# MLP first matmul, seven-product pairs: how the three PSUM accumulators X, Y and Z share the two "pj" banks

A Trainium2 kernel in Tile, reviewed for correctness before it was run.

## The reference

~~~python
import math
import jax, jax.numpy as jnp
from jax import lax
import numpy as np
D_MODEL = 1024
BATCH = 1
SEQ = 512
DEPTH = 2
N_MIXERS = 2
CHUNK = 64
A_HEADS = 8
A_DK = 128
A_DV = 128
A_CONV = 5
A_W = A_HEADS * A_DK
A_VW = A_HEADS * A_DV
A_CONV_CH = 2 * A_W + A_VW
A_IN = 2 * A_W + 2 * A_VW + 4 * A_HEADS
B_HEADS = 4
B_DK = 128
B_DV = 256
B_RANK = 16
B_TAU = 16.0
B_KW = B_HEADS * B_DK
B_VW = B_HEADS * B_DV
B_IN = 2 * B_KW + 2 * B_VW + 2 * B_RANK
D_FF = 4 * D_MODEL
DEEPNORM_ALPHA = (2 * DEPTH) ** 0.25
DEEPNORM_BETA = (8 * DEPTH) ** -0.25
LN_EPS = 1e-5
RMS_EPS = 1e-6
N_A_LAYERS = (DEPTH + 1) // 2
N_B_LAYERS = DEPTH // 2
kernel_name = "hybrid_gdn_gla_deepnorm_encoder"
F32 = jnp.float32
def _layernorm(x, g, b):
    xf = x.astype(F32)
    mu = jnp.mean(xf, axis=-1, keepdims=True)
    xc = xf - mu
    var = jnp.mean(xc * xc, axis=-1, keepdims=True)
    return (xc * lax.rsqrt(var + LN_EPS) * g.astype(F32) + b.astype(F32)).astype(x.dtype)
def _rmsnorm(x, g):
    return x * lax.rsqrt(jnp.mean(x * x, axis=-1, keepdims=True) + RMS_EPS) * g.astype(F32)
def _l2norm(x):
    return x * lax.rsqrt(jnp.sum(x * x, axis=-1, keepdims=True) + 1e-6)
def _flip(t):
    return jnp.flip(t, axis=2)
def _depthwise_conv(u, w):
    k = w.shape[0]
    return lax.conv_general_dilated(
        u, w[:, None, :], window_strides=(1,), padding=[(k // 2, k // 2)],
        dimension_numbers=("NWC", "WIO", "NWC"), feature_group_count=u.shape[-1])
def _gated_delta_chunked(q, k, v, beta, g):
    bn, h, s, dk = q.shape
    dv = v.shape[-1]
    n = s // CHUNK
    q = q.reshape(bn, h, n, CHUNK, dk)
    k = k.reshape(bn, h, n, CHUNK, dk)
    v = v.reshape(bn, h, n, CHUNK, dv)
    beta = beta.reshape(bn, h, n, CHUNK)
    gc = jnp.cumsum(g.reshape(bn, h, n, CHUNK), axis=-1)
    causal = jnp.tril(jnp.ones((CHUNK, CHUNK), bool))
    strict = jnp.tril(jnp.ones((CHUNK, CHUNK), bool), -1)
    decay_mat = jnp.exp(jnp.where(causal, gc[..., :, None] - gc[..., None, :], -jnp.inf))
    kb = k * beta[..., None]
    a_mat = jnp.where(strict, jnp.einsum('bhncd,bhnsd->bhncs', kb, k) * decay_mat, 0.0)
    lhs = a_mat + jnp.eye(CHUNK, dtype=F32)
    rhs = jnp.concatenate([v * beta[..., None], kb * jnp.exp(gc)[..., None]], axis=-1)
    sol = lax.linalg.triangular_solve(lhs, rhs, left_side=True, lower=True, unit_diagonal=True)
    u, w = sol[..., :dv], sol[..., dv:]
    qk = jnp.einsum('bhncd,bhnsd->bhncs', q, k) * decay_mat
    q_dec = q * jnp.exp(gc)[..., None]
    k_dec = k * jnp.exp(gc[..., -1:] - gc)[..., None]
    g_last = jnp.exp(gc[..., -1])
    xs = tuple(jnp.moveaxis(t, 2, 0) for t in (qk, q_dec, k_dec, u, w, g_last))
    def step(state, inp):
        qk_c, qd_c, kd_c, u_c, w_c, gl_c = inp
        v_new = u_c - jnp.einsum('bhcd,bhde->bhce', w_c, state)
        o = jnp.einsum('bhcd,bhde->bhce', qd_c, state) + jnp.einsum('bhcs,bhse->bhce', qk_c, v_new)
        state = state * gl_c[..., None, None] + jnp.einsum('bhcd,bhce->bhde', kd_c, v_new)
        return state, o
    s0 = jnp.zeros((bn, h, dk, dv), F32)
    _, o = lax.scan(step, s0, xs)
    return jnp.moveaxis(o, 0, 2).reshape(bn, h, s, dv)
def _gla_chunked(q, k, v, log_a):
    bn, h, s, dk = q.shape
    dv = v.shape[-1]
    n = s // CHUNK
    def to_chunks(t):
        return jnp.moveaxis(t.reshape(bn, h, n, CHUNK, t.shape[-1]), 2, 0)
    qc, kc, vc = to_chunks(q), to_chunks(k), to_chunks(v)
    bc = jnp.cumsum(to_chunks(log_a), axis=3)
    causal = jnp.tril(jnp.ones((CHUNK, CHUNK), bool))[:, :, None]
    def step(state, inp):
        q_c, k_c, v_c, b_c = inp
        dec = jnp.exp(jnp.where(causal, b_c[:, :, :, None, :] - b_c[:, :, None, :, :], -jnp.inf))
        scores = jnp.einsum('bhid,bhjd,bhijd->bhij', q_c, k_c, dec)
        o = jnp.einsum('bhid,bhde->bhie', q_c * jnp.exp(b_c), state) + jnp.einsum('bhij,bhje->bhie', scores, v_c)
        b_last = b_c[:, :, -1:, :]
        state = jnp.exp(b_last[:, :, 0, :])[..., None] * state + jnp.einsum(
            'bhjd,bhje->bhde', k_c * jnp.exp(b_last - b_c), v_c)
        return state, o
    s0 = jnp.zeros((bn, h, dk, dv), F32)
    _, o = lax.scan(step, s0, (qc, kc, vc, bc))
    return jnp.moveaxis(o, 0, 2).reshape(bn, h, s, dv)
def _mixer_gdn(h, w_in, conv_w, a_log, dt_bias, norm_g, w_out):
    bn, s, _ = h.shape
    proj = jnp.matmul(h, w_in).astype(F32)
    qkv = jax.nn.silu(_depthwise_conv(proj[..., :A_CONV_CH], conv_w.astype(F32)))
    z = proj[..., A_CONV_CH:A_CONV_CH + A_VW]
    ba = proj[..., A_CONV_CH + A_VW:].reshape(bn, s, 2, 2, A_HEADS)
    def heads(t, d):
        return t.reshape(bn, s, A_HEADS, d).transpose(0, 2, 1, 3)
    q = _l2norm(heads(qkv[..., :A_W], A_DK)) * (A_DK ** -0.5)
    k = _l2norm(heads(qkv[..., A_W:2 * A_W], A_DK))
    v = heads(qkv[..., 2 * A_W:], A_DV)
    beta = jax.nn.sigmoid(ba[:, :, 0]).transpose(2, 0, 3, 1)
    g = (-jnp.exp(a_log.astype(F32)) * jax.nn.softplus(ba[:, :, 1] + dt_bias.astype(F32))).transpose(2, 0, 3, 1)
    o_f = _gated_delta_chunked(q, k, v, beta[0], g[0])
    o_b = _flip(_gated_delta_chunked(_flip(q), _flip(k), _flip(v), _flip(beta[1]), _flip(g[1])))
    o = (o_f + o_b).transpose(0, 2, 1, 3)
    o = _rmsnorm(o, norm_g) * jax.nn.silu(z.reshape(bn, s, A_HEADS, A_DV))
    return jnp.matmul(o.reshape(bn, s, A_VW).astype(w_out.dtype), w_out)
def _mixer_gla(h, w_in, gate_w2, gate_b, norm_g, w_out):
    bn, s, _ = h.shape
    proj = jnp.matmul(h, w_in).astype(F32)
    def heads(t, d):
        return t.reshape(bn, s, B_HEADS, d).transpose(0, 2, 1, 3)
    q = heads(proj[..., :B_KW], B_DK) * (B_DK ** -0.5)
    k = heads(proj[..., B_KW:2 * B_KW], B_DK)
    v = heads(proj[..., 2 * B_KW:2 * B_KW + B_VW], B_DV)
    r = proj[..., 2 * B_KW + B_VW:2 * B_KW + 2 * B_VW]
    gl = proj[..., 2 * B_KW + 2 * B_VW:].reshape(bn, s, 2, B_RANK)
    gate_logit = jnp.einsum('bsnr,nrk->nbsk', gl, gate_w2.astype(F32)) + gate_b.astype(F32)[:, None, None, :]
    log_a = (jax.nn.log_sigmoid(gate_logit) / B_TAU).reshape(2, bn, s, B_HEADS, B_DK).transpose(0, 1, 3, 2, 4)
    o_f = _gla_chunked(q, k, v, log_a[0])
    o_b = _flip(_gla_chunked(_flip(q), _flip(k), _flip(v), _flip(log_a[1])))
    o = (o_f + o_b).transpose(0, 2, 1, 3)
    o = _rmsnorm(o, norm_g) * jax.nn.silu(r.reshape(bn, s, B_HEADS, B_DV))
    return jnp.matmul(o.reshape(bn, s, B_VW).astype(w_out.dtype), w_out)
def _sq_relu_mlp(h, w1, w2):
    a = jax.nn.relu(jnp.matmul(h, w1))
    return jnp.matmul(a * a, w2)
def setup_inputs(seed: int = 0) -> dict:
    key = jax.random.key(seed)
    ks = jax.random.split(key, 20)
    nrm = jax.random.normal
    x = nrm(ks[0], (BATCH, SEQ, D_MODEL), F32)
    a_w_in = nrm(ks[1], (N_A_LAYERS, D_MODEL, A_IN), F32) * D_MODEL ** -0.5
    a_conv = nrm(ks[2], (N_A_LAYERS, A_CONV, A_CONV_CH), F32) * A_CONV ** -0.5
    a_alog = jnp.log(jax.random.uniform(ks[3], (N_A_LAYERS, 2, A_HEADS), F32, 1.0, 16.0))
    dt = jnp.exp(jax.random.uniform(ks[4], (N_A_LAYERS, 2, A_HEADS), F32, math.log(1e-3), math.log(1e-1)))
    a_dt_bias = dt + jnp.log(-jnp.expm1(-dt))
    a_norm_g = 1.0 + 0.02 * nrm(ks[5], (N_A_LAYERS, A_DV), F32)
    a_w_out = nrm(ks[6], (N_A_LAYERS, A_VW, D_MODEL), F32) * (A_VW ** -0.5 * DEEPNORM_BETA)
    b_w_in = nrm(ks[7], (N_B_LAYERS, D_MODEL, B_IN), F32) * D_MODEL ** -0.5
    b_gate_w2 = nrm(ks[8], (N_B_LAYERS, 2, B_RANK, B_KW), F32) * B_RANK ** -0.5
    b_gate_b = 0.1 * nrm(ks[9], (N_B_LAYERS, 2, B_KW), F32)
    b_norm_g = 1.0 + 0.02 * nrm(ks[10], (N_B_LAYERS, B_DV), F32)
    b_w_out = nrm(ks[11], (N_B_LAYERS, B_VW, D_MODEL), F32) * (B_VW ** -0.5 * DEEPNORM_BETA)
    ln1_g = 1.0 + 0.02 * nrm(ks[12], (DEPTH, D_MODEL), F32)
    ln1_b = 0.02 * nrm(ks[13], (DEPTH, D_MODEL), F32)
    mlp_w1 = nrm(ks[14], (DEPTH, D_MODEL, D_FF), F32) * D_MODEL ** -0.5
    mlp_w2 = nrm(ks[15], (DEPTH, D_FF, D_MODEL), F32) * (D_FF ** -0.5 * DEEPNORM_BETA)
    ln2_g = 1.0 + 0.02 * nrm(ks[16], (DEPTH, D_MODEL), F32)
    ln2_b = 0.02 * nrm(ks[17], (DEPTH, D_MODEL), F32)
    return {"x": x, "a_w_in": a_w_in, "a_conv": a_conv, "a_alog": a_alog, "a_dt_bias": a_dt_bias,
            "a_norm_g": a_norm_g, "a_w_out": a_w_out, "b_w_in": b_w_in, "b_gate_w2": b_gate_w2,
            "b_gate_b": b_gate_b, "b_norm_g": b_norm_g, "b_w_out": b_w_out, "ln1_g": ln1_g,
            "ln1_b": ln1_b, "mlp_w1": mlp_w1, "mlp_w2": mlp_w2, "ln2_g": ln2_g, "ln2_b": ln2_b}
def reference(x, a_w_in, a_conv, a_alog, a_dt_bias, a_norm_g, a_w_out, b_w_in, b_gate_w2,
              b_gate_b, b_norm_g, b_w_out, ln1_g, ln1_b, mlp_w1, mlp_w2, ln2_g, ln2_b):
    for i in range(DEPTH):
        j = i // N_MIXERS
        if i % N_MIXERS == 0:
            m = _mixer_gdn(x, a_w_in[j], a_conv[j], a_alog[j], a_dt_bias[j], a_norm_g[j], a_w_out[j])
        else:
            m = _mixer_gla(x, b_w_in[j], b_gate_w2[j], b_gate_b[j], b_norm_g[j], b_w_out[j])
        x = _layernorm(DEEPNORM_ALPHA * x + m.astype(x.dtype), ln1_g[i], ln1_b[i])
        x = _layernorm(DEEPNORM_ALPHA * x + _sq_relu_mlp(x, mlp_w1[i], mlp_w2[i]).astype(x.dtype), ln2_g[i], ln2_b[i])
    return x
_drawn_inputs = setup_inputs
def setup_inputs(seed=0):
    import zlib
    import numpy as np
    out = dict(_drawn_inputs(seed))
    spreads = {}
    factors = {'a_norm_g': 8.0, 'b_gate_b': 6.308, 'b_norm_g': 8.0}
    for name, (base, spread) in spreads.items():
        noise = np.random.default_rng([zlib.crc32(name.encode()), seed]).standard_normal(out[name].shape)
        drawn = base * np.exp(spread * noise) if base else spread * noise
        out[name] = __import__('jax').numpy.asarray(drawn.astype(out[name].dtype))
    for name, factor in factors.items():
        out[name] = (out[name] * factor).astype(out[name].dtype)
    return out
~~~

## The kernel before

This version passed the check below.

Parts that the change does not touch are left out, as marked.

~~~python
import contextlib
import math
import numpy as np
import concourse.bass as bass
from concourse import mybir
from concourse.masks import make_identity
F32 = mybir.dt.float32
F32R = mybir.dt.float32r
BF16 = mybir.dt.bfloat16
F16 = mybir.dt.float16
AF = mybir.ActivationFunctionType
ALU = mybir.AluOpType
AX = mybir.AxisListType
PSUM = bass.MemoryType.PSUM
P = 128
S = 512
D = 1024
KT = D // P
NT = S // P
FF = 4096
ALPHA = 4.0 ** 0.25
LN_EPS = 1e-5
RMS_EPS = 1e-6
class Ctx:
    def __init__(self, tc, nc, pools):
# ... lines 26 to 28 left out
        self.ident = self.const.tile([P, P], F32, name="ident")
        make_identity(nc_, self.ident[:, :])
        self.bias = {}
        for i, v in enumerate((LN_EPS, RMS_EPS, -0.5 * math.log(P), 1.0 / D, -1.0 / D)):
            self.bias[v] = self.const.tile([P, 1], F32, name=f"bias{i}")
# ... lines 34 to 36 left out
        for pool, n in ((self.const, 24), (self.small, 8)):
            nc.vector.memset(pool.tile([P, n], F32, name="room", bufs=1), 0.0)
# ... lines 39 to 47 left out
    def in_order(self, engine):
# ... lines 49 to 53 left out
        for i in list(traced[start:]):
            if i.engine == engine:
                if prev is not None:
                    self.tc.add_manual_dep(
# ... lines 58 to 61 left out
    def banks(self, **bufs):
        with contextlib.ExitStack() as es:
            self.psum = {tag: es.enter_context(self.tc.tile_pool(name="ps" + tag, bufs=n, space=PSUM))
                         for tag, n in bufs.items()}
            yield
    def bank(self, shape, dt, name, tag):
        return self.psum[tag].tile(list(shape), dt, name=name, tag=tag)
    def wtile(self, name, shape, at=0):
        t = self.whl.tile([P, D + 32], F32R, name=name, tag=name)
        return t[:, at // 4:at // 4 + math.prod(shape[1:])].rearrange("p (a b) -> p a b", b=shape[-1])
    def split(self, src, shape, pool=None, by_dma=False, at=0):
# ... lines 73 to 75 left out
        else:
            pool, hi, lo, bufs = pool
            if pool:
                hi = pool.tile(shape, F32R, name=hi, tag=hi, bufs=bufs)
                lo = pool.tile(shape, F32R, name=lo, tag=lo, bufs=bufs)
# ... lines 81 to 87 left out
    def wcols(self, w, c0, n=P, pool=None, late=(), by_dma=False, at=0):
        st = self.wst.tile([P, KT, n], F32, name="wst", tag="wst")
# ... lines 90 to 94 left out
    def wrows(self, w, r0, c0, pool=None):
        st = self.wst.tile([P, 2, 512], F32, name="wst", tag="wst")
        self.dma(st, w[r0 // (2 * P), c0 // 512])
        return self.split(st, [P, 2, 512], pool)
    def mm3(self, ps, ah, al, bh, bl, start, stop, **kw):
# ... lines 100 to 102 left out
        self.last_mm = mm(ps, al, bh, start=False, stop=stop, **kw)
    def proj_cm(self, w, c0, tag, n=P, name="pj", parts=None):
        wh, wl = parts or self.wcols(w, c0, n)
        ps = self.bank([P, S], F32, name=name, tag=tag)
# ... lines 107 to 140 left out
    def new_x(self):
        self.xth = self.big.tile([P, KT, S], F32R, name="xth", tag="xth")
        self.xtl = self.big.tile([P, KT, S], F32R, name="xtl", tag="xtl")
# ... lines 144 to 155 left out
    def rsqrt(self, out, x, n, eps, times=None):
        nc = self.nc
        y = self.small.tile([P, n], F32, name="rsy", tag="rsy")
        t = self.small.tile([P, n], F32, name="rst", tag="rst")
# ... lines 160 to 164 left out
        if times is not None:
            yt = self.small.tile([P, n], F32, name="rsv", tag="rsv")
# ... lines 167 to 177 left out
    def layernorm(self, z, out, par, last=False, sums=None):
        nc = self.nc
        st = self.small.tile([P, 2, 6], F32, name="bst", tag="bst")
        mv = self.small.tile([P, 2], F32, name="bmv", tag="bmv")
        rstd = self.small.tile([P, 1], F32, name="rstd", tag="rstd")
        if sums:
            sums, junk = sums
            sq = self.small.tile([P, 2], F32, name="lnq", tag="lnq")
# ... lines 186 to 207 left out
    def norm_halves(self, z, par, s, vs, order, by_dma=None):
        nc = self.nc
        V, A = nc.vector, nc.scalar
        mv = self.small.tile([P, 2], F32, name="bmv", tag="bmv")
        tv = self.small.tile([P, 2], F32, name="lnt", tag="lnt")
        rstd = self.small.tile([P, 1], F32, name="rstd", tag="rstd")
# ... lines 214 to 227 left out
    def new_xt(self):
        self.xt = [self.big.tile([P, D], F32, name=f"xt{t}", tag=f"xt{t}") for t in range(NT)]
# ... lines 230 to 256 left out
    def out_last(self, w, ks, lhs, z, tags, par, homes=None, xtags=("tp",), ahead=None, in_ps=True):
# ... lines 258 to 262 left out
        if not in_ps:
            sums = [self.small.tile([P, 2], F32, name="lns", tag="lns") for t in range(NT)]
            stats = [[self.small.tile([P, 2], F32, name=f"lnv{q}", tag=f"lnv{q}") for q in range(2)] for t in range(NT)]
# ... lines 266 to 280 left out
                    self.layernorm([pss[t, 0], pss[t, 1]], self.xh(t), par)
                else:
                    self.norm_halves(z[t], par, sums[t], stats[t], (0, 1))
                if t < NT - 2:
                    self.xpose(t, self.xt[t], xtags)
        with self.tc.issue_after(self.normed[1].ins):
            self.xpose(NT - 2, self.xt[NT - 2], xtags)
        self.xpose(NT - 1, self.xt[NT - 1], xtags)
def mlp(c, w1, w2, g, b, out=None, extra=None, room=0):
    tc, nc = c.tc, c.nc
    V, A, T = nc.vector, nc.scalar, nc.tensor
    G = 4
    GF = FF // G // P
    HF = GF // 2
    HT = S // 2
    with c.banks(pj=2, X=2, Y=2, Z=2), tc.tile_pool(name="mlp", bufs=2) as pool:
        touched = set()
        blocks = {}
        parts = {}
        RING = {"ah": ("ah", "al", 2), "w2": ("w2h", "w2l", 3), "raw": ("w2r", "w2r", 8)}
        def ring(name):
            return (pool, *RING[name])
        def gap(n):
            if n:
                V.memset(pool.tile([P, n // 4], F32, name="gap", tag=f"gap{n}", bufs=1), 0.0)
        gap(room)
        def act(ps, h):
            A.activation(h, ps, AF.Relu)
            A.activation(h, h, AF.Square)
        def raw():
            return pool.tile([P, 2, 512], F32, name="w2r", tag="w2r", bufs=8)
        def load(gi, i, j, where=None):
            for q in range(2):
                blocks[i, j, q] = t = where.tile([P, 2, 512], F32, name="wst", tag="wst") if where else raw()
                c.dma(t, w2[(gi * GF + i * HF) // 2 + q, j])
        def split(i, homes=None, first=None):
            i_, j_ = {1: (0, 0), 2: (1, 0), 3: (1, 1), 4: (1, 0), 5: (0, 0), 6: (0, 0), 7: (0, 1)}[i]
            if homes is True:
                parts[i] = [c.split(blocks[i_, j_, q], [P, 2, 512], None if q else ring("w2"), at=32) for q in range(2)]
            else:
                parts[i] = [c.split(blocks[i_, j_, q], [P, 2, 512], homes if homes and q else first or ring("w2"), bool(homes) and (i == 7 or i == 4 and q == 0))
                            for q in range(2)]
            if homes:
                for x, y in {1: (((0, 0), (0, 1)), ((0, 1), (1, 1))), 5: (((0, 0), (1, 1)),), 2: (((1, 0), (0, 0)),)}.get(i, ()):
                    plus(x, y, i > 1 or y == (1, 1))
                return
            sums = {1: ((0, 0), (0, 1)), 2: ((0, 1), (1, 1)), 5: ((0, 0), (1, 1)), 6: ((1, 0), (0, 0))}
            if i in sums:
                plus(*sums[i], True)
        def plus(a, b, by_dma):
            for q in range(2):
                if by_dma:
                    nc.gpsimd.dma_start(blocks[a + (q,)], blocks[b + (q,)], accum_op=ALU.add)
                else:
                    V.tensor_tensor(blocks[a + (q,)], blocks[a + (q,)], blocks[b + (q,)], ALU.add)
        def new_h():
            return [pool.tile([P, HF, S], F32, name="h", tag="h", bufs=3) for _ in range(2)]
        def x_blocks(xa):
            lh, rh = slice(0, HT), slice(HT, S)
            k0, k1 = slice(0, KT // 2), slice(KT // 2, KT)
            def parts_of(k, t):
                return c.xth[:, k, t], c.xtl[:, k, t]
            def whole(k, t):
                f = raw().rearrange("p a (b t) -> p (a b) t", t=HT)
                hi, lo = parts_of(k, t)
                V.tensor_tensor(f, hi.bitcast(F32), lo.bitcast(F32), ALU.add)
                return f
            with tc.issue_after(c.last_lo.ins):
                f11, f12, f21, f22 = whole(k0, lh), whole(k1, lh), whole(k0, rh), whole(k1, rh)
            yield
            V.tensor_tensor(f22, f22, f21, ALU.subtract)
            V.tensor_tensor(f21, f11, f21, ALU.subtract)
            V.scalar_tensor_tensor(f11, f22, -1.0, f11, ALU.mult, ALU.subtract)
            V.scalar_tensor_tensor(f12, f12, -1.0, f11, ALU.mult, ALU.subtract)
            yield
            xa.update({1: parts_of(k0, lh), 2: parts_of(k1, lh), 4: parts_of(k1, rh)})
            gap(96)
            for i, f in ((5, f22), (6, f11), (7, f21), (3, f12)):
                xa[i] = c.split(f, [P, KT // 2, HT], pool=(pool, f"xh{i}", f"xl{i}", 1))
            yield
        class Pair:
            def __init__(self, gi, p):
                self.gi, self.p = gi, p
                self.t = []
                for j in range(2):
                    t = c.wst.tile([P, KT, P], F32, name="wst", tag="wst")
                    c.dma(t, w1[gi * GF + 2 * p + j])
                    self.t.append(t)
            def prepare(self):
                (t0, t1), h = self.t, KT // 2
                plus = lambda a, b: V.tensor_tensor(a, a, b, ALU.add)
                w12 = c.split(t0, [P, KT, P], at=64)
                plus(t0[:, :h, :], t1[:, :h, :])
                plus(t1[:, :h, :], t1[:, h:, :])
                plus(t0[:, h:, :], t0[:, :h, :])
                w5 = [c.wtile(n, [P, KT, P], 64) for n in ("wh", "wl")]
                A.copy(w5[0][:, :h, :], t0[:, :h, :])
                V.tensor_tensor(w5[1][:, :h, :], t0[:, :h, :], w5[0][:, :h, :].bitcast(F32), ALU.subtract)
                plus(t0[:, :h, :], t1[:, h:, :])
                plus(t0[:, h:, :], t1[:, h:, :])
                lo, hi = slice(0, h), slice(h, KT)
                self.w = {1: (w12, lo), 2: (w12, hi), 5: (w5, lo)}
            def late(self, j, products):
                w = c.split(self.t[j], [P, KT, P], at=64)
                self.w.update({products[0]: (w, slice(0, KT // 2)), products[1]: (w, slice(KT // 2, KT))})
            def mm(self, ps, i, new=True):
                (wh, wl), sl = self.w[i]
                wh, wl = wh[:, sl, :], wl[:, sl, :]
                xh, xl = xa[i]
                for k in range(KT // 2):
                    c.mm3(ps, wh[:, k, :], wl[:, k, :], xh[:, k, :], xl[:, k, :], new and k == 0, k == KT // 2 - 1,
                          skip_group_check=True)
            def products(self, h):
                f = 2 * self.p
                h0, h1 = [h[f // HF][:, (f + j) % HF, :] for j in range(2)]
                l, r = slice(0, HT), slice(HT, S)
                x, yz = c.bank([P, 2, HT], F32, name="fx", tag="pj"), c.bank([P, 2, HT], F32, name="fyz", tag="pj")
                X, Z, Y = x[:, 0, :], yz[:, 0, :], yz[:, 1, :]
                self.mm(X, 1)
                A.copy(h0[:, l], X)
                yield
                self.mm(Z, 2)
                with tc.high_priority(offset=200):
                    V.tensor_tensor(h0[:, l], h0[:, l], Z, ALU.add)
                yield
                self.mm(X, 6, False)
                A.copy(h1[:, l], X)
                yield
                self.mm(Y, 5, False)
                A.copy(h1[:, r], Y)
                yield
                self.mm(X, 7, False)
                with tc.high_priority(offset=200):
                    V.tensor_tensor(h1[:, r], h1[:, r], X, ALU.add)
                yield
                self.mm(Y, 3, False)
                with tc.high_priority(offset=200):
                    V.tensor_tensor(h1[:, l], h1[:, l], Y, ALU.add)
                A.activation(h1, h1, AF.Relu, scale=-1.0)
                A.activation(h1, h1, AF.Square)
                yield
                self.mm(X, 4, False)
                A.activation(h0[:, l], h0[:, l], AF.Relu)
                A.activation(h0[:, r], X, AF.Relu)
                A.activation(h0, h0, AF.Square)
                yield
        def feature(gi, f, h, parts=None):
            act(c.proj_cm(w1, (gi * GF + f) * P, "pj", parts=parts), h[f // HF][:, f % HF, :])
        def pair(src, where="ah"):
            return c.split(src, [P, HF, HT], pool=ring(where))
        def add(t, hf, ps, op=ALU.add):
            xs = c.xh(t)[hf]
            if (t, hf) not in touched:
                touched.add((t, hf))
                V.scalar_tensor_tensor(xs, xs, ALPHA, ps, ALU.mult, op)
            else:
                V.tensor_tensor(xs, xs, ps, op)
        def quarters(h):
            return [h[j][:, :, HT * i:HT * i + HT] for i in range(2) for j in range(2)]
        def banks(tag):
            return [c.bank([P, 512], F32, name="p" + tag, tag=tag) for _ in range(2)]
        def chunks(bk, a, i, new, by_tile=False, behind=None):
            if i not in parts:
                split(i)
            ws = parts.pop(i)
            order = [(q, j) for j in range(2) for q in range(2)] if by_tile else [(q, j) for q in range(2) for j in range(2)]
            for q, j in order:
                wh, wl = ws[q]
                sl = slice(j * P, (j + 1) * P)
                for k in (2 * q, 2 * q + 1):
                    c.mm3(bk[j], a[0][:, k, sl], a[1][:, k, sl], wh[:, k % 2, :], wl[:, k % 2, :],
                          new and k == 0, k == HF - 1, skip_group_check=True)
                if behind and j != q:
                    behind()
                yield
        def product(*args):
            for _ in chunks(*args):
                pass
        def second(gi, h, a):
            a11, a12, a21, a22 = quarters(h)
            tags = "ZX" if gi + 2 == G else "XZ"
            X, Y, Z = banks(tags[0]), banks("Y"), None
            load(gi, 1, 0)
            def upto(i):
                if i == 5:
                    V.tensor_tensor(a21, a22, a21, ALU.subtract)
                elif i == 6:
                    V.scalar_tensor_tensor(a11, a21, -1.0, a11, ALU.mult, ALU.subtract)
                elif i == 7:
                    V.scalar_tensor_tensor(a21, a11, -1.0, a22, ALU.mult, ALU.subtract)
                elif i == 3:
                    V.scalar_tensor_tensor(a12, a12, -1.0, a11, ALU.mult, ALU.subtract)
                b = pair({2: a12, 5: a21, 6: a11, 7: a21, 3: a12, 4: a22}[i])
                split(i)
                return b
            steps = ((1, 2, 0, 0, ALU.add, None), (2, 5, 0, 0, ALU.add, None), (5, 6, 2, 1, ALU.subtract, None),
                     (6, 7, 0, 1, ALU.subtract, (0, 0)), (7, 3, 2, 1, ALU.subtract, (0, 1)),
                     (3, 4, 0, 1, ALU.subtract, (1, 1)), (4, None, 2, 0, ALU.add, None))
            for i, nx, t, hf, op, more in steps:
                if i == 2:
                    Z = banks(tags[1])
                bk = Z if i == 2 else Y if i in (5, 3) else X
                for n, _ in enumerate(chunks(bk, a, i, i in (1, 2, 5))):
                    if n == 0 and nx:
                        b = upto(nx)
                    if n == 3:
                        for j in range(2):
                            add(t + j, hf, bk[j], op)
                        if more:
                            load(gi + 1, *more)
                    yield
                a = b
        def last(gi, h, a):
            homes = {i: (pool, f"xh{k}", f"xl{k}", 1) for i, k in ((5, 3), (2, 7), (6, 6), (7, 3), (4, 7))}
            homes[3] = ring("raw")
            wide = lambda dt: pool.tile([P, HF, S], dt, name="h", tag="h", bufs=3)
            a11, a12, a21, a22 = quarters(h)
            sums = [c.small.tile([P, 2], F32, name="lns", tag="lns") for t in range(NT)]
            stats = [[c.small.tile([P, 2], F32, name=f"lnv{q}", tag=f"lnv{q}") for q in range(2)] for t in range(NT)]
            par, wide_par = [], []
            for src, tag in ((g, "xh5"), (b, "xl5")):
                t = pool.tile([P, 2, 512], F32, name="ln", tag=tag, bufs=1)
                nc.gpsimd.dma_start(t, src.rearrange("(q n) -> q n", q=2).partition_broadcast(P))
                wide_par.append(t)
                par += [t[:, 0, :], t[:, 1, :]]
            if out is None:
                c.new_x()
            ET = mybir.EngineType
            orders = contextlib.ExitStack()
            for e in (ET.Pool, ET.Activation, ET.DVE):
                orders.enter_context(c.in_order(e))
            def full(t, hf, ps, sign=1.0, junk=None):
                xs = c.xh(t)[hf]
                s = sums[t][:, hf:hf + 1]
# ... lines 515 to 527 left out
            def turn():
                if out is None:
                    t = todo.pop(0)
                    c.xpose(t, c.xt[t], ("pj", "Z"))
            todo = [0, 1]
            X, Y, Z = banks("X"), banks("Y"), banks("Z")
# ... lines 534 to 591 left out
        specs = [(c.ahead[f] if f < len(c.ahead) else c.wcols(w1, f * P, pool=ring("ah") if f == 3 else None, at=64,
                                                                 late=() if out is None else (c.last_hi, c.last_lo)),
                  "pj", ("pj", "pj", "X", "X")[f]) for f in range(4)]
        for f, ps in enumerate(c.proj_halves(specs)):
            act(ps, h[0][:, f, :])
# ... lines 597 to 614 left out
        if extra:
            extra(lambda: pool.tile([P, P], F32, name="tmp", tag="tmp", bufs=2))
# ... lines 617 to 654 left out
def sel_masks(c, pool, tmp):
# ... lines 656 to 658 left out
    for w in (1, 2, 4, 8, 16, 32, 64, 128):
# ... lines 660 to 667 left out
        if w != 2:
            m = pool.tile([P, P], mybir.dt.uint8, name=f"mu{w}", tag=f"mu{w}", bufs=1)
# ... lines 670 to 677 left out
B_H, B_DV = 4, 256
class GlaConst:
    def __init__(self, c, pool, gate_b, norm_g, tmp):
        nc = c.nc
        self.masks = sel_masks(c, pool, tmp)
        self.gb = pool.tile([P, 2, B_H], F32, name="gb", bufs=1)
        nc.gpsimd.dma_start(self.gb, gate_b.rearrange("n (h p) -> p n h", p=P), allow_slow_non_contiguous=True)
        self.ngb = pool.tile([P, 2, B_H], F32, name="ngb", bufs=1)
        nc.gpsimd.tensor_scalar(self.ngb, self.gb, -1.0, None, ALU.mult)
        self.gcol = pool.tile([P, B_DV // P], F32, name="gcol", bufs=1)
        nc.gpsimd.dma_start(self.gcol, norm_g.rearrange("(i p) -> p i", p=P), allow_slow_non_contiguous=True)
def gla(c, gc, w_in, gate_w2, w_out, ln_g, ln_b, w_next):
    tc, nc = c.tc, c.nc
    H = B_H
    with c.banks(ac=2, tp=2, pj=4), tc.tile_pool(name="gla", bufs=2) as pool:
        oth = pool.tile([P, KT, S], F32R, name="oth", tag="oth", bufs=1)
        otl = pool.tile([P, KT, S], F32R, name="otl", tag="otl", bufs=1)
        gst = c.wst.tile([P, KT, 32], F32, name="gst", tag="wst")
        w_in, w_vr, w_g = w_in
        c.dma(gst, w_g)
        specs = [(c.side_by_side(gst, 32), "gps", "ac")]
        specs += [(c.wcols(w_in, c0, late=late, by_dma=True, at=64), nm, "pj")
                  for i, (c0, nm, late) in enumerate(((0, "pjq", c.late), (H * P, "pjk", c.normed)))]
        R = slice(0, 32), slice(32, 64), slice(64, 96)
        w2f = c.wst.tile([96, 2, S], F32, name="w2f", tag="wst")
# ... lines 703 to 705 left out
        w2r = [pool.tile([96, S], F32R, name=f"w2r{d}", bufs=1) for d in range(2)]
        with c.in_order(mybir.EngineType.PE):
            gps, *qk0 = c.proj_halves(specs, at={(0, 2, 4 * j): lambda t=2 + j: c.xpose(t, c.xt[t], ("tp", "pj")) for j in range(2)})
        glr = []
        for d in range(2):
# ... lines 711 to 713 left out
        for d in range(2):
            g = pool.tile([96, S], F32R, name=f"glr{d}", bufs=1)
# ... lines 716 to 719 left out
        par = c.load_ln(ln_g, ln_b, lambda i: pool.tile([P, 512], F32, name=f"ln{i}", bufs=1))
# ... lines 721 to 725 left out
        with c.in_order(mybir.EngineType.PE):
            list(heads[0].qk(qk0))
            done = [heads[0].gates(d) for d in range(2)]
            def stream():
                for h in range(H):
                    yield from heads[h].vr({} if h else dict(zip((2, 3), done)))
                    yield from heads[h + 1].qk() if h + 1 < H else c.out_pieces(w_out, early, lhs, z, "pj")
            work = stream()
            def behind(n):
# ... lines 735 to 753 left out
        c.new_x()
        c.out_last(w_out, [list(range(KT // 2, KT))] * 2, lhs, z, ("pj",), par,
                   [(pool, "oah", "oal", 1), (pool, "v", "sr", 2), (pool, "F", "F", 2), (pool, "v", "sr", 2)],
                   ahead=lambda: c.take_ahead(w_next, 3), in_ps=False)
class GlaHead:
# ... lines 759 to 761 left out
    def t2(self, name, bufs=2):
        return self.pool.tile([P, S], F32, name=name, tag=name, bufs=bufs)
    def gates(self, d):
        c, h = self.c, self.h
        V, A = c.nc.vector, c.nc.scalar
        glr, w2r, gb, ngb, _ = self.consts
        if d == 0:
            self.F = self.pool.tile([P, 2, S], F32, name="F", tag="F", bufs=2)
# ... lines 770 to 779 left out
    def qk(self, ps=None):
        c, h = self.c, self.h
        A = c.nc.scalar
        self.q, self.k = self.t2("q"), self.t2("k")
        for i, (t, nm) in enumerate(((self.q, "pjq"), (self.k, "pjk"))):
            if ps is None:
                wh, wl = c.wcols(self.w_in, (i * B_H + h) * P)
                bk = c.bank([P, S], F32, name=nm, tag="pj")
                for k in range(KT):
                    c.mm3(bk, wh[:, k, :], wl[:, k, :], c.xth[:, k, :], c.xtl[:, k, :], k == 0, k == KT - 1)
# ... lines 790 to 800 left out
    def vr(self, late):
        c, h, pool = self.c, self.h, self.pool
        A = c.nc.scalar
        self.v = pool.tile([P, NT, B_DV], F32, name="v", tag="v", bufs=2)
        self.sr = pool.tile([P, NT, B_DV], F32, name="sr", tag="sr", bufs=2)
        ps = None
        for q in range(KT // 2):
            st = c.wst.tile([P, 2, 2 * B_DV], F32, name="wst", tag="wst")
# ... lines 809 to 811 left out
            if ps is None:
                ps = [c.bank([P, 2 * B_DV], F32, name="pjv", tag="pj") for _ in range(NT)]
            for t in range(NT):
                sl = slice(t * P, (t + 1) * P)
# ... lines 816 to 824 left out
    def levels(self):
        c, pool, q, k = self.c, self.pool, self.q, self.k
        V, A, T = c.nc.vector, c.nc.scalar, c.nc.tensor
        t2 = self.t2
        F = self.F
        self.E = E = pool.tile([P, 2, S], F32, name="E", tag="E", bufs=1)
        c.nc.gpsimd.memset(E, 1.0)
        self.sc = sc = pool.tile([P, NT, P], F32, name="sc", tag="sc", bufs=2)
# ... lines 833 to 873 left out
    def states(self, behind, level):
        c, pool, q, k, v, sc = self.c, self.pool, self.q, self.k, self.v, self.sc
        V, A, T = c.nc.vector, c.nc.scalar, c.nc.tensor
        t2 = self.t2
        F, E = self.F, self.E
# ... lines 879 to 888 left out
        for d in range(2):
# ... lines 890 to 893 left out
            o = pool.tile([P, NT, P], F32, name=f"kdt{d}", tag=f"kdt{d}", bufs=1)
# ... lines 895 to 898 left out
        for i in range(NT - 1):
            for d in range(2):
# ... lines 901 to 905 left out
                nw = pool.tile([P, B_DV], F32, name=f"st{d}", tag=f"st{d}", bufs=3)
# ... lines 907 to 912 left out
        self.ss = c.small.tile([P, NT], F32, name="ss", tag="ss")
        self.ob = {}
        for n in (1, 2, 0, 3):
# ... lines 916 to 923 left out
            o = pool.tile([P, B_DV], F32, name="o", tag="o", bufs=4)
            A.copy(o, ops)
            sq = pool.tile([P, B_DV], F32, name="sq", tag="sq", bufs=1)
            A.activation(sq, o, AF.Square, scale=float(B_DV) ** -0.5, accum_out=self.ss[:, n:n + 1])
            self.ob[n] = o
    def norm(self):
        c, h = self.c, self.h
        V, A, T = c.nc.vector, c.nc.scalar, c.nc.tensor
        gcol = self.consts[-1]
        rs = c.small.tile([P, NT], F32, name="rs", tag="rs")
# ... lines 934 to 944 left out
A_H = 8
NEG = -1e30
class GdnConst:
    def __init__(self, c, pool, dram, w_in, w_g, a_log, dt_bias, conv_w, norm_g, x):
        self.c, self.pool, self.dram = c, pool, dram
        nc = c.nc
        G, V = nc.gpsimd, nc.vector
        M = 4 * A_H
        st = c.wst.tile([P, KT, M], F32, name="bst", tag="wst")
        k0 = c.wst.tile([P, KT, P], F32, name="wst", tag="wst")
# ... lines 955 to 964 left out
        cw = pool.tile([120, P], F32, name="cw0", tag="cf", bufs=2)
        c.dma(cw, conv_w.rearrange("k (t p) -> (k t) p", p=P))
        bia = pool.tile([P, 2 * A_H], F32, name="bia", bufs=1)
        coef = pool.tile([P, M], F32, name="coef", bufs=1)
        c.dma(bia, dt_bias.rearrange("d h -> (d h)").partition_broadcast(P))
        c.dma(coef[:, 2 * A_H:], a_log.rearrange("d h -> (d h)").partition_broadcast(P))
        self.cum = [pool.tile([P, P], F32, name=f"cum{d}", tag="vn", bufs=9) for d in range(2)]
        for d in range(2):
            self.tri(self.cum[d], d, False, 1.0, 0.0)
        self.ones = pool.tile([P, P], F32, name="ones", tag="vn", bufs=9)
        V.memset(self.ones, 1.0)
        self.pz = {}
        for s in (4, 8, 16, 32, 64):
            self.pz[s] = pool.tile([P, 2 * NT, P], F16, name=f"pz{s}", bufs=1)
            V.memset(self.pz[s], 0.0)
        self.gates(st, k0, bia, coef, cw)
        self.ng = pool.tile([P, 1], F32, name="ng", bufs=1)
        nc.sync.dma_start(self.ng, norm_g.unsqueeze(1), allow_slow_non_contiguous=True)
        self.masks()
    def tri(self, t, d, strict, keep, drop):
        G = self.c.nc.gpsimd
# ... lines 986 to 988 left out
    def masks(self):
        c, pool = self.c, self.pool
        G = c.nc.gpsimd
        self.idh = pool.tile([P, P], F16, name="idh", bufs=1)
        G.tensor_copy(self.idh, c.ident)
        self.nd = pool.tile([P, P], F32, name="nd", bufs=1)
        G.tensor_scalar(self.nd, c.ident, -1.0, 1.0, ALU.mult, ALU.add)
        self.same4 = pool.tile([P, P], F16, name="same4", bufs=1)
        self.off = {}
        prev = None
        for w in (4, 8, 16, 32):
            f = pool.tile([P, P], F32, name="blk", tag="cf", bufs=2)
# ... lines 1001 to 1008 left out
            else:
                m = pool.tile([P, NT, P], F16, name=f"off{w // 2}", bufs=1)
# ... lines 1011 to 1014 left out
        ic = pool.tile([P, P // 4, 4], F32, name="ic", tag="cf", bufs=2)
# ... lines 1016 to 1020 left out
        self.ic = pool.tile([P, 4], F16, name="icc", bufs=1)
        G.tensor_copy(self.ic, ic[:, 0, :])
        sf = pool.tile([4, 2, P], F32, name="self", tag="E", bufs=2)
# ... lines 1024 to 1028 left out
        self.after = later = pool.tile([P, 2, P], F32, name="later", bufs=1)
        for d in range(2):
            self.tri(later[:, d, :], d, False, 0.0, NEG)
        self.later = self.dram.tile([P, 2, NT, P], F32, name="laterd", bufs=1)
# ... lines 1033 to 1040 left out
    def gates(self, st, k0, bia, coef, cw):
        c, pool = self.c, self.pool
        nc = c.nc
        G, V = nc.gpsimd, nc.vector
        M = 4 * A_H
# ... lines 1046 to 1058 left out
        self.sum2 = pool.tile([2 * M, M], F32, name="sum2", bufs=1)
        iv = c.ident[:2 * M, :2 * M].rearrange("p (d s r) -> p d s r", s=2, r=16)
        V.tensor_tensor(self.sum2.rearrange("p (d r) -> p d r", r=16), iv[:, :, 0, :], iv[:, :, 1, :], ALU.add)
        with c.in_order(mybir.EngineType.PE):
            idle = c.bank([P, NT, P], F32, name="idle", tag="pj")
            for i in range(20):
                nc.tensor.transpose(idle[:, i % NT, :], c.ident, c.ident)
# ... lines 1066 to 1083 left out
            for f, t in ((keys, 0), (keys, 1), (small, 0), (small, 1), (keys, 2), (small, 2), (keys, 3), (small, 3)):
                f(t)
            cwp = c.bank([P, P], F32, name="cwp", tag="pj")
            nc.tensor.transpose(cwp[:, :120], cw, c.ident[:120, :120])
        self.cw = pool.tile([P, 5, 24], F32, name="cw", bufs=1)
# ... lines 1089 to 1091 left out
        yr = pool.tile([2 * M, S], F32, name="yr", tag="E", bufs=2)
# ... lines 1093 to 1096 left out
        def row(name, tag=None, bufs=1):
            return pool.tile([P, NT, M], F32, name=name, tag=tag or name, bufs=bufs)
# ... lines 1099 to 1121 left out
    def sums(self):
        c, pool, y = self.c, self.pool, self.y
        nc = c.nc
        V = nc.vector
# ... lines 1126 to 1131 left out
        self.gc = pool.tile([P, NT, 2, 8], F32, name="gc", bufs=1)
        self.tot = pool.tile([P, NT, 2, 8], F32, name="tot", bufs=1)
# ... lines 1134 to 1136 left out
        self.lg = pool.tile([P, NT, 2, 8], F32, name="lg", bufs=1)
        self.tg = pool.tile([P, NT, 2, 8], F32, name="tg", bufs=1)
        V.tensor_tensor(self.lg, self.lnb, self.gc, ALU.subtract)
        V.tensor_tensor(self.tg, self.lg, self.tot, ALU.add)
        self.egl = pool.tile([P, NT, 2, 8], F32, name="egl", bufs=1)
        nc.scalar.activation(self.egl, self.tot, AF.Exp)
def gdn(c, w_in, conv_w, a_log, dt_bias, norm_g, w_out, ln_g, ln_b, x, xt, w_next):
    tc, nc = c.tc, c.nc
    w_in, w_g = w_in
    with c.banks(ch=2, pj=3, tp=1, ac=2), tc.tile_pool(name="gdn", bufs=1) as pool, \
            tc.tile_pool(name="gdr", bufs=1, space=bass.MemoryType.DRAM) as dram:
        g = GdnConst(c, pool, dram, w_in, w_g, a_log, dt_bias, conv_w, norm_g, xt)
        hi = [c.big.tile([P, 2, S], F32R, name=f"oh{t}", tag=f"xt{t}") for t in range(NT)]
        lo = [pool.tile([P, 2, S], F32R, name="ol", tag="ol", bufs=NT) for t in range(NT)]
# ... lines 1151 to 1156 left out
        def load_z(hf):
            if hf:
                tl = pool.tile([P, NT, S], F32, name="z", tag="sil", bufs=3)
            else:
                tl = heads[-1].next.kq
                more = [heads[-1].t2("kt", 3).rearrange("p n i -> p (n i)"),
                        pool.tile([P, 2, S], F32, name="qd", tag="qd", bufs=2)[:, 0, :]]
# ... lines 1164 to 1171 left out
        for i in range(A_H + 2):
# ... lines 1173 to 1179 left out
            if i >= A_H:
                load_z(i - A_H)
                run(c.out_pieces(w_out, early, lhs, z, "pj", (i - A_H,), 1))
            if old:
                run(old.finish(done))
        par = c.load_ln(ln_g, ln_b, lambda j: pool.tile([P, S], F32, name="lnp", tag=("ath", "atl", "a4", "Xd")[j]))
        c.new_x()
        c.new_xt()
        c.out_last(w_out, [[6, 7]] * 2, lhs, z, ("pj", "ac"), par,
                   [(pool, "oah", "oal", 1), (pool, "ol", "ol", NT)], ahead=lambda: c.take_ahead(w_next, 3))
class GdnHead:
    def __init__(self, c, pool, g, h, w_in, ohi, olo):
        self.c, self.pool, self.g, self.h, self.w_in, self.ohi, self.olo = c, pool, g, h, w_in, ohi, olo
    def t2(self, name, bufs, dt=F32):
        return self.pool.tile([P, NT, P], dt, name=name, tag=name, bufs=bufs)
    def t8(self, name, bufs):
        return self.pool.tile([P, 2 * NT, P], F16, name=name, tag=name, bufs=bufs)
# ... lines 1197 to 1210 left out
    def new_tile(self):
        self.sil = self.pool.tile([P, 4, S], F32, name="sil", tag="sil", bufs=3)
# ... lines 1213 to 1216 left out
    def project(self, done):
        c, pool, g, h = self.c, self.pool, self.g, self.h
        A = c.nc.scalar
# ... lines 1220 to 1222 left out
        for i, ci in enumerate((A_H + h, h, 2 * A_H + h, 3 * A_H + h)):
            if h == 0 and i == 0:
                ps = g.k0
            else:
                with g.then() if h == 0 else contextlib.nullcontext():
                    wh, wl = c.wcols(self.w_in, ci * P)
                ps = c.bank([P, S], F32, name="pj" + "kqvz"[i], tag="pj")
                for k in range(KT):
                    c.mm3(ps, wh[:, k, :], wl[:, k, :], c.xth[:, k, :], c.xtl[:, k, :], k == 0, k == KT - 1)
# ... lines 1232 to 1249 left out
            if i == 1:
                self.e = pool.tile([P, 2, NT, P], F32, name="E", tag="E", bufs=2)
# ... lines 1252 to 1260 left out
    def rows(self, done):
        c, pool, g, h = self.c, self.pool, self.g, self.h
        V, A, T = c.nc.vector, c.nc.scalar, c.nc.tensor
        kq = self.kq
        ssp = c.small.tile([P, 2, NT], F32, name="ssp", tag="ssp")
        junk = pool.tile([P, P], F32, name="junk", tag="junk", bufs=2)
# ... lines 1267 to 1276 left out
        lnr = c.small.tile([P, 2, NT], F32, name="lnr", tag="lnr")
        A.activation(lnr, ssp, AF.Ln, bias=c.bias[RMS_EPS])
        rdn = c.small.tile([P, 2, NT], F32, name="rw", tag="rw")
        rw = rdn.rearrange("p d n -> p n d")
        self.cj = cj = c.small.tile([P, NT, 2], F32, name="cj", tag="cj")
        lnk = lnr[:, 0, :].unsqueeze(2).to_broadcast([P, NT, 2])
        V.scalar_tensor_tensor(rw, lnk, -0.5, g.gc[:, :, :, h], ALU.mult, ALU.add)
        self.qd = pool.tile([P, 2, NT, P], F32, name="qd", tag="qd", bufs=2)
# ... lines 1285 to 1289 left out
        pos = c.small.tile([P, NT, 2], F32, name="neg", tag="neg")
        A.activation(pos, rw, AF.Exp)
        kds = c.small.tile([P, NT, 2], F32, name="kds", tag="kds")
        V.scalar_tensor_tensor(kds, lnk, -0.5, g.tg[:, :, :, h], ALU.mult, ALU.add)
        A.activation(kds, kds, AF.Exp)
        self.fq = c.small.tile([P, NT], F32, name="fq", tag="fq")
        self.fq2 = c.small.tile([P, NT], F32, name="c0", tag="c0")
# ... lines 1297 to 1302 left out
    def spread(self, rdn):
# ... lines 1304 to 1306 left out
        rt = pool.tile([2 * NT, P], F32, name="rt", tag="rt", bufs=2)
        c.nc.scalar.copy(rt, rtp)
        row = g.dram.tile([2 * NT, P], F32, name="row", tag="row", bufs=3)
# ... lines 1310 to 1313 left out
    def turn_rows(self, rw):
        c, V, g = self.c, self.c.nc.vector, self.g
        g.sel = [self.pool.tile([4, P], F32R, name=f"sel{d}", tag="vn", bufs=9) for d in range(2)]
        rs = c.small.tile([P, NT, 4], F32R, name="rsp", tag="rsp")
# ... lines 1318 to 1325 left out
        self.rt = self.pool.tile([4, S], F32R, name="rt0", tag="on", bufs=2)
# ... lines 1327 to 1341 left out
    def solve(self, done):
        c, pool, g, h = self.c, self.pool, self.g, self.h
        V, A, T = c.nc.vector, c.nc.scalar, c.nc.tensor
        U = 2 * NT
# ... lines 1346 to 1374 left out
        for it in range(3):
# ... lines 1376 to 1379 left out
            nd = pool.tile([P, U, 4], F16, name="dc", tag="dc", bufs=2)
# ... lines 1381 to 1476 left out
        self.xf = pool.tile([P, U, P], F32, name="xf", tag="xf", bufs=1)
# ... lines 1478 to 1486 left out
    def recur(self, done):
        c, pool, g, h = self.c, self.pool, self.g, self.h
        V, A, T = c.nc.vector, c.nc.scalar, c.nc.tensor
# ... lines 1490 to 1497 left out
        for step in range(NT):
# ... lines 1499 to 1505 left out
            if step:
                m1 = both("m1", lambda d: (self.kc(ns[d]), cur[d]))
                for d, n in enumerate(ns):
                    rhs[d] = pool.tile([P, P], F32, name="r", tag="r", bufs=3)
# ... lines 1510 to 1513 left out
            for d, n in enumerate(ns):
                states[d][n] = cur[d]
                if step < NT - 1:
                    vds[d] = pool.tile([P, P], F32, name="vd", tag="vd", bufs=3)
                    A.mul(vds[d], m2[:, d, :], self.kds[:, n, d:d + 1])
            for d, n in enumerate(ns):
                vn = pool.tile([P, P], F32, name="vn", tag="vn", bufs=9)
# ... lines 1521 to 1523 left out
            if step < NT - 1:
                m3 = both("m3", lambda d: (self.kt[:, ns[d], :], vds[d]))
                for d, n in enumerate(ns):
                    sn = pool.tile([P, P], F32, name="sn", tag="sn", bufs=10)
# ... lines 1528 to 1542 left out
    def finish(self, done):
        c, pool, g, op = self.c, self.pool, self.g, self.op
        V, A, T = c.nc.vector, c.nc.scalar, c.nc.tensor
        ss = c.small.tile([P, NT], F32, name="oss", tag="ss")
        junk = pool.tile([P, P], F32, name="junk", tag="junk", bufs=2)
        for n in range(NT):
            A.activation(junk, op[:, n, :], AF.Square, accum_out=ss[:, n:n + 1])
        rs_ = c.small.tile([P, NT], F32, name="ors", tag="rs")
# ... lines 1551 to 1559 left out
        p = pool.tile([P, S], F32, name="p", tag="on", bufs=2)
# ... lines 1561 to 1593 left out
_INS = ["x", "a_w_in", "a_conv", "a_alog", "a_dt_bias", "a_norm_g", "a_w_out", "b_w_in", "b_gate_w2",
        "b_gate_b", "b_norm_g", "b_w_out", "ln1_g", "ln1_b", "mlp_w1", "mlp_w2", "ln2_g", "ln2_b"]
def body(tc, nc, a, out):
    with contextlib.ExitStack() as es:
        def pool(name, bufs, **kw):
            return es.enter_context(tc.tile_pool(name=name, bufs=bufs, **kw))
# ... lines 1600 to 1603 left out
        with tc.tile_pool(name="gcst", bufs=1) as gp:
# ... lines 1605 to 1609 left out
def kernel(**inputs):
# ... lines 1611 to 1615 left out
    for name, v in packed({name: np.asarray(inputs[name]) for name in _INS}).items():
        v = np.ascontiguousarray(v)
        arrays[f"in_{name}"] = v
        aps[name] = nc.dram_tensor(f"in_{name}", v.shape, mybir.dt.from_np(v.dtype), kind="ExternalInput").ap()
    out = nc.dram_tensor("out_0", (1, S, D), F32, kind="ExternalOutput").ap()
# ... lines 1621 to 1625 left out
~~~

## The change

The seven-product (Strassen-Winograd style) form of the MLP's first matmul keeps three half-width accumulators in two PSUM banks. The change regroups them: X and the short-lived Z become the two halves of one bank named `fxz`, and Y gets a bank of its own, `fy`. The bank count, product order and evacuation code stay as they were. Y's two products no longer share a bank with Z.

~~~diff
--- before.py
+++ after.py
@@ -393,10 +393,10 @@
             def products(self, h):
                 f = 2 * self.p
                 h0, h1 = [h[f // HF][:, (f + j) % HF, :] for j in range(2)]
                 l, r = slice(0, HT), slice(HT, S)
-                x, yz = c.bank([P, 2, HT], F32, name="fx", tag="pj"), c.bank([P, 2, HT], F32, name="fyz", tag="pj")
-                X, Z, Y = x[:, 0, :], yz[:, 0, :], yz[:, 1, :]
+                xz, y = c.bank([P, 2, HT], F32, name="fxz", tag="pj"), c.bank([P, 2, HT], F32, name="fy", tag="pj")
+                X, Z, Y = xz[:, 0, :], xz[:, 1, :], y[:, 0, :]
                 self.mm(X, 1)
                 A.copy(h0[:, l], X)
                 yield
                 self.mm(Z, 2)
~~~

## The check

The check is the build for the chip, then a run in the instruction-level simulator with its race detector on. The run must end, and the outputs must be finite and agree with the reference within bounds. The ways it can end:

A. it passes
B. a data race: two accesses to the same memory (SBUF, PSUM or DRAM) that nothing orders, a PSUM bank conflict among them
C. a semaphore race: a wait that different increments can meet, or an increment or clear that is not ordered with a wait and can change what the wait sees
D. deadlock or hang: instructions wait on each other for ever, whether the build finds the cycle, the simulator stops, or the run times out
E. NaN or inf turns up in an output or on the way
F. wrong values: finite, but they differ from the reference by more than the check allows
G. a read of memory that was never written or still holds another tile's data, or an access out of bounds
H. the build refuses the kernel: no space, an operand or instruction that the hardware rules do not allow, or a check of the builder such as low-precision accumulation
I. the chip stops the program with an error

## The review, before the run

**PSUM written-bits in `products` (highest risk).** `mm` passes `new and k == 0` as the start flag, so only `self.mm(X, 1)` and `self.mm(Z, 2)` start a group. Products 6, 5, 7, 3 and 4 all pass `False`. The Trainium skill's "PSUM — Partial Sum Buffer" page says a starting matmul clears the bits of the whole 2 KiB bank on the quadrants it writes, but leaves the data. A later matmul without start then adds where the bit is set and overwrites where it is clear.

Each tile is `[P, 2, HT]` in F32, which is 2 × 256 × 4 = 2048 bytes, exactly one bank. Which accumulators share a bank therefore decides what each start clears.

Old layout:
- X is alone. Product 1 starts it and 6, 7 and 4 add, so X runs P1, P1+P6, P1+P6+P7, P1+P6+P7+P4.
- Z and Y share. Z's start clears Y's half too, so `self.mm(Y, 5, False)` overwrites at k = 0 and adds afterwards. Y's missing start was supplied by Z.

New layout:
- X and Z share. Product 1 sets the bits of columns 0–255. Product 2's start clears all 512 columns and sets only 256–511 again.
- `self.mm(X, 6, False)` finds X's bits clear at its first write, so it overwrites. X becomes P6, not P1+P6, and P1 is missing from every later read of X.
- Y is alone and nothing starts its bank. Columns 0–255 carry whatever bits the slot's previous tenant left. A previous pair's X, a previous Y or a full-width projection all leave them set, so product 5 adds to stale sums.

`second` confirms the intended chains: X takes 1, 6, 7, 4; Y takes 5, 3; Z takes 2. There each has its own bank, and the start set is `i in (1, 2, 5)`. With Y alone in a bank, product 5 needs a start that `products` does not give it.

**Size of the error.** `A.copy(h0[:, l], X)` runs before Z's start, so h0-left = P1+P2 stays right. h1-left should be P1+P6+P5+P3 and loses P1 while gaining stale data. h1-right has the same two faults. h0-right, read from X after product 4, loses P1. P1 is a contraction over four of the eight k tiles, so the errors are comparable to the activations. Three quarters of each pair's output is wrong, in both layers' MLPs. LayerNorm cannot hide that.

**Stale read or NaN.** The accumulation onto Y's leftovers happens inside the matmul. The old version also issued an unstarted product 5 into bytes its tile had not written, and it passed. A check that treats every unstarted matmul as a read would have refused that version. A check aware of the bits could still refuse this one, so G keeps some weight. The mlp pools cover all eight banks, which earlier phases used, so leftovers should be finite.

**Ordering.** `A.copy` of X and the PE write of Z now touch one bank, but they belong to one tile, so Tile serialises them. The same holds for the DVE read of Z before product 6. This costs overlap and causes no race.

**Slots.** Two `pj` tiles per pair with `pj=2`, as before. `fy` is first written at product 5 instead of product 2, which only delays its slot. No circular wait is visible.

**Shapes and reads.** X, Y and Z are still `[P, 256]` views, and the unused half of `fy` is never read. Evacuation lines are untouched. `skip_group_check=True` keeps the group check from objecting.

**Least trustworthy place:** `self.mm(X, 6, False)` after `self.mm(Z, 2)` in the shared bank, with `self.mm(Y, 5, False)` in a bank nobody starts as the second fault.

A 3%, B 1%, C 1%, D 2%, E 3%, F 75%, G 12%, H 2%, I 1%.

Forecast: F

## The result

The version read memory that it had not written, or went out of bounds.

~~~text
RuntimeError: Attempt to read data for psum tensor fy_6160 (id: 405) accessed memory that's potentially conflicting with
  - pj_6007 (line 68, 
~~~

## The repair

A later version passed the same check. Against the failing version:

~~~diff
--- before.py
+++ after.py
@@ -393,26 +393,26 @@
             def products(self, h):
                 f = 2 * self.p
                 h0, h1 = [h[f // HF][:, (f + j) % HF, :] for j in range(2)]
                 l, r = slice(0, HT), slice(HT, S)
                 xz, y = c.bank([P, 2, HT], F32, name="fxz", tag="pj"), c.bank([P, 2, HT], F32, name="fy", tag="pj")
                 X, Z, Y = xz[:, 0, :], xz[:, 1, :], y[:, 0, :]
                 self.mm(X, 1)
                 A.copy(h0[:, l], X)
                 yield
-                self.mm(Z, 2)
+                self.mm(Z, 2, False)
                 with tc.high_priority(offset=200):
                     V.tensor_tensor(h0[:, l], h0[:, l], Z, ALU.add)
                 yield
                 self.mm(X, 6, False)
                 A.copy(h1[:, l], X)
                 yield
-                self.mm(Y, 5, False)
+                self.mm(Y, 5)
                 A.copy(h1[:, r], Y)
                 yield
                 self.mm(X, 7, False)
                 with tc.high_priority(offset=200):
                     V.tensor_tensor(h1[:, r], h1[:, r], X, ALU.add)
                 yield
                 self.mm(Y, 3, False)
                 with tc.high_priority(offset=200):
                     V.tensor_tensor(h1[:, l], h1[:, l], Y, ALU.add)
~~~

## Which parts matter

Each of these was run through the same check:

- only the part of the repair at lines 402 to 402 (from `self.mm(Z, 2)`) of the failing version: read memory that it had not written, or went out of bounds, as before
- only the part of the repair at lines 409 to 409 (from `self.mm(Y, 5, False)`) of the failing version: gave wrong values ("output 0 (1, 512, 1024): relative error 5.396e-01 (under 2e-2 is asked for); farthest at (0, 337, 49): -1.4656671285629272 for 1.7618622779846191")

## Why

**The cause.** The change altered which accumulators share a PSUM bank and left the start flags alone. In `mm` the start flag is `new and k == 0`, so only `self.mm(X, 1)` and `self.mm(Z, 2)` start a group. Products 6, 5, 7, 3 and 4 pass `False`.

Each tile is `[P, 2, HT]` in F32: 2 × 256 × 4 = 2048 bytes, one whole bank. The Trainium skill's "PSUM — Partial Sum Buffer" page says that a starting matmul clears the written-bits of the whole bank on the quadrants it writes. An unstarted matmul then adds where a bit is set and overwrites where it is clear.

Before the change, Z and Y shared `fyz`. Z's start also cleared Y's columns, so `self.mm(Y, 5, False)` overwrote on its first write. It read nothing old, and the version passed.

**The message.** After the change `fy` holds Y alone, and nothing starts that bank.
- An earlier tile of the bank, `pj_6007`, had left data there. The bits over it were still set.
- The first matmul of `self.mm(Y, 5, False)` therefore adds, which means reading those bytes under the name `fy`.
- The simulator reports a read "for psum tensor fy_6160" as "potentially conflicting with" `pj_6007`.
- Line 68 is the `return self.psum[tag].tile(...)` of `bank`, where these tiles are made.

**The second fault.** Product 1 sets the bits of X. `self.mm(Z, 2)` then starts a group in the same bank and clears them. `self.mm(X, 6, False)` overwrites, and P1 drops out of X for products 6, 7 and 4. Product 6 comes before product 5 in the code, but this loss raises no error, so the refused read over Y is what ends the run.

**The repair.** Both lines are needed, and the runs of parts separate them.
- `self.mm(Y, 5)` gives Y its own start, so the bits are cleared and the old bytes are overwritten. With this line alone the refused read is gone. The output is still wrong, with relative error 5.396e-01, because Z's start still clears X's bits and product 6 overwrites P1.
- `self.mm(Z, 2, False)` stops that clearing. Z needs no start of its own: product 1's start has already cleared all 512 columns and set only 0 to 255, so Z's first write overwrites. With this line alone the run is refused as before, because Y is still unstarted.

Together they pass, values included. This cures the arithmetic: every accumulator begins on clear bits, and no start falls inside another's open sum. Since the tile lines are the same in the failing and repaired versions, the regrouping itself is usable.

**Not settled.** The message is cut off and does not name the reading instruction. That it is product 5's matmul, and not `A.copy(h1[:, r], Y)`, is inferred from the bit rule; the refusal going away with line 409 alone agrees with it but does not by itself tell the two apart. Which call made `pj_6007`, and which pair was running, cannot be counted from the printed lines. The values the failing version would have produced if let through were not seen.

## On a chip

Yes, by the Trainium skill's "PSUM — Partial Sum Buffer" page: the chip does not guard these rules and gives wrong numbers with no error. Y would add product 5 to whatever the bank's last user left where the bits are set, and X would lose product 1 when product 6 overwrites it, because Z's start has cleared its bits. No chip run is shown.

## The review in hindsight

The review found both faults and their lines, but forecast F and gave G 12%.

The step that went wrong is under "Stale read or NaN". It says "The old version also issued an unstarted product 5 into bytes its tile had not written, and it passed", and the next sentence rightly concludes that a check which counts every unstarted matmul as a read is ruled out. That pass is no evidence against a check that follows the bits: in the old version Z's start had cleared Y's bits, so product 5 overwrote and read nothing.

The review had already written that in the new layout the bits stay set and that "product 5 adds to stale sums". Here an add onto a set bit is a read of another tile's bytes, which is exactly case G. The fault lies in the weighing: the review gave most weight to such a read passing unnoticed until the values were compared, although the same paragraph allowed that a bit-aware check "could still refuse this one".

It also ranked the loss of P1 from X first and Y's missing start second. The loss of P1 is silent, whereas Y's stale add is a read that a checker can refuse during the run, so Y decides how the version fails first. The wrong values it predicted from X did appear once Y alone was repaired.

## What to carry to other kernels

When PSUM accumulators are regrouped into banks, recheck every start flag. Unless the region was zeroed beforehand, check that each accumulator's first matmul either carries its own start or finds its bits clear from an earlier start on the same bank and quadrants, with no matmul write to its columns since. Check also that no start falls on that bank and those quadrants while another sum there is still open.
An unstarted matmul in a bank nobody has started, where an earlier tile left its bits set, reads that tile's data. The simulator here refused such a read before any values were compared.
With two faults, ask which one a checker sees during the run; here the partial sum that was overwritten after its bits were cleared stayed silent until the outputs were compared.
